# A change to a kernel

A Trainium2 kernel in raw Bass. Each change is traced through the code before it is run; then its result is given, and at the end why.

## The inputs

From the reference program:

~~~python
D_MODEL = 1024
BATCH = 1
SEQ = 256
DEPTH = 2
CTX_LEN = 256
GRID_W = 64
CHUNK = 64
CONV_W = 5
EPS = 1e-6
SSD_HEAD_DIM = 64
SSD_INNER = D_MODEL
SSD_HEADS = SSD_INNER // SSD_HEAD_DIM
SSD_GROUPS = 2
SSD_STATE = 128
SSD_CONV_DIM = SSD_INNER + 2 * SSD_GROUPS * SSD_STATE
GLA_HEADS = 4
GLA_KEY = D_MODEL // 2
GLA_VAL = D_MODEL
GLA_DK = GLA_KEY // GLA_HEADS
GLA_DV = GLA_VAL // GLA_HEADS
GLA_GATE_RANK = 16
GLA_GATE_NORM = 16.0
GDN_DK = 128
GDN_DV = 128
GDN_QK_HEADS = D_MODEL // GDN_DK
GDN_V_HEADS = 2 * GDN_QK_HEADS
GDN_KEY = GDN_QK_HEADS * GDN_DK
GDN_VAL = GDN_V_HEADS * GDN_DV
GDN_CONV_DIM = 2 * GDN_KEY + GDN_VAL
D_FF = ((8 * D_MODEL + 3 * 256 - 1) // (3 * 256)) * 256
EV_SPLITS = (SSD_INNER, SSD_CONV_DIM, SSD_HEADS, SSD_HEADS,
             GLA_KEY, GLA_KEY, GLA_VAL, GLA_VAL, GLA_GATE_RANK, GLA_GATE_RANK)
EV_IN = sum(EV_SPLITS)
EV_OUT = SSD_INNER + GLA_VAL
OD_IN = sum(OD_SPLITS)
OD_OUT = GDN_VAL
~~~

The reference program's inputs, by name, type and shape:

~~~text
x: float32 [1, 256, 1024]
c: float32 [1, 1024]
ctx: float32 [1, 256, 1024]
c_ctx: float32 [1024]
mod_w: float32 [2, 1024, 6144]
mod_b: float32 [2, 6144]
norm_mix: float32 [2, 1024]
norm_ffn: float32 [2, 1024]
ffn_w1: float32 [2, 1024, 2816]
ffn_w3: float32 [2, 1024, 2816]
ffn_w2: float32 [2, 2816, 1024]
ev_w_in: float32 [1, 1024, 5696]
ssd_conv_w: float32 [1, 5, 1536]
ssd_conv_b: float32 [1, 1536]
ssd_dt_bias: float32 [1, 2, 16]
ssd_a_log: float32 [1, 2, 16]
ssd_d: float32 [1, 16]
ssd_norm: float32 [1, 1024]
gla_gate_w: float32 [1, 2, 16, 512]
gla_gate_b: float32 [1, 2, 512]
gla_norm: float32 [1, 256]
ev_w_out: float32 [1, 2048, 1024]
od_w_in: float32 [1, 1024, 6208]
gdn_conv_w: float32 [1, 5, 4096]
gdn_dt_bias: float32 [1, 2, 16]
gdn_a_log: float32 [1, 2, 16]
gdn_norm: float32 [1, 128]
od_w_out: float32 [1, 2048, 1024]
final_norm: float32 [1024]
~~~

## The kernel

This version passes the check below. Parts that the changes do not touch are left out, as marked.

~~~python
from contextlib import ExitStack
import numpy as np
import concourse.bass as bass
from concourse import mybir
P = 128
F32 = mybir.dt.float32
ALU = mybir.AluOpType
ACT = mybir.ActivationFunctionType
AX_X = mybir.AxisListType.X
D = 1024
KC = D // P
CTX = 256
LAT = 256
T = CTX + LAT
TT = T // P
# ... lines 16 to 55 left out
NROW = 144
# ... lines 57 to 95 left out
def gdn_masks():
# ... lines 97 to 103 left out
    for ty in range(2):
        for h in range(2):
            d = h ^ ty
            rows = slice(64 * h, 64 * h + 64)
            out[rows, ty, rows] = beyond[d]
            out[rows, 2 + ty, rows] = incl[d]
            out[rows, 4 + ty, rows] = inner[d]
            out[rows, 6, 64 * ty:64 * ty + 64] = incl[d]
            out[rows, 7, 64 * ty:64 * ty + 64] = span[d]
    return out
MOD_FIRST = 4
# ... lines 115 to 121 stand in the diff
class Plan:
    def __init__(self):
        self.blocks = []
# ... lines 125 to 129 left out
    def block(self, stage, cols, kc, outs_end):
# ... lines 131 to 133 left out
        elif outs_end is None:
            self.n_rows += 1
            release = ("rows", self.n_rows)
# ... lines 137 to 182 left out
def pack_weights(w):
# ... lines 184 to 189 left out
    def wide(mat, c0, n, kcs=(KC,)):
# ... lines 191 to 252 left out
def backbone(nc, x_in, w_in, cols_in, rows_in, gate_in, const_in, out):
    plan = make_plan()
    ctx = ExitStack()
    with ctx:
# ... lines 257 to 266 left out
        rows = sb("rows", [1, NROW])
        mod = sb("mod", [P, 2, 48, 2])
        gain = sb("gain", [P, 2, 2, KC, 2])
        wide = sb("wide", [P, 3, T])
        small = sb("small", [P, 1024])
        gl_tmp = sb("gl_tmp", [P, T])
# ... lines 273 to 275 left out
        ws = sb("ws", [P, 9216])
        arena = sb("arena", [P, 20480])
        extra = sb("extra", [P, 3072])
        psum = ctx.enter_context(nc.psum_tensor("psum", [P, 8, 512], F32))
# ... lines 280 to 285 left out
        def area(where, start, *dims):
            n = int(np.prod(dims))
            a = where[:, start:start + n]
            assert start + n <= where.shape[1], (start, dims)
            names = "abcd"[:len(dims)]
            if len(dims) == 1:
                return a
            kw = {names[i]: dims[i] for i in range(len(dims) - 1)}
            return a.rearrange(f"p ({' '.join(names)}) -> p {' '.join(names)}", **kw)
# ... lines 295 to 361 left out
        b_lane = area(small, 896, 4, 32)
        g_state = area(ws, 0, 2, V_H, P)
        g_inv = (area(ws, 4096, 32, 64), area(ws, 6144, 32, 64))
        g_r = (area(ws, 8192, 4, P), area(extra, 2560, 4, P))
        g_vn = area(ws, 8704, 4, P)
# ... lines 367 to 372 left out
        homes = ((ws[:, 0:2048], ws[:, 2048:4096], ws[:, 6144:8192]),
                 (extra[:, 0:2048], ws[:, 2048:4096], ws[:, 0:2048]),
                 (ring[:, 0, :], ring[:, 1, :], ring[:, 2, :]),
                 (extra[:, 0:2048], ring[:, 1, :], ring[:, 2, :]))
        def u_flat(b):
            return homes[b][0]
# ... lines 379 to 389 stand in the diff
            return rs_k[:, i * T:(i + 1) * T] if i < 8 else rs_q[:, (i - 8) * LAT:(i - 7) * LAT]
        def l2_src(i):
            return k1[:, i] if i < 8 else q1[:, i - 8]
# ... lines 393 to 398 stand in the diff
            return d, k, h, TILE_AT[d][k]
        def tiles_done(p):
            return p // 4 * 2 + max(p % 4 - 2, 0)
# ... lines 402 to 419 left out
        def half_bank(b, hf):
            return ((4, 5), (7, 3), (0, 1), (0, 1))[b][hf]
# ... lines 422 to 436 left out
        SUMMED = 20
        MOD1_COPIED = {MOD1_SLOTS[m]: MOD1_EARLY + m // 2 for m in range(1, len(MOD1_SLOTS), 2)}
        MOD1_TAKEN = {i + 1: q for i, q in MOD1_COPIED.items()}
# ... lines 440 to 446 stand in the diff
            return ty, ab, 2 * s + ab, ty * 4 + 2 * s + ab
        def batch(b):
            s, ty = b // 2, b % 2
# ... lines 450 to 481 left out
        S = {n: sem(n) for n in """
            ab_ln ab_raw beta c_ready decay dt_ln dt_raw edge edge_sums eps_set final_ready gk
            gk_ln gk_raw gl_ready gla_att gla_exp gla_far gla_kdec gla_lv gla_masked gla_near gla_out
            gla_qk gla_scores gla_taken gla_zeroed h_ready hidden k_copied k_tok k_tok1 k_tr k_tr1 l2_ln l2_mul l2_rs
            l2_sq l2_sum merged gated_last mix_rs mix_transposed mixed banks_zeroed mod_columns mod_copied mod_rows mod_taken mod1_used rows_copied rows_spread rs scaled
            square square_used ssd_bc ssd_diag ssd_dt ssd_exp ssd_masked ssd_p ssd_pair ssd_r ssd_seg ssd_summed ssd_x ssd_y
            dt_copied dt_turned late_rows late_copied late_columns late_taken summed neg_eg beta_lanes inv_zeroed z_done z_taken z_ready
            """.split()}
        conv_sems = {stage: {n: sem(f"{n}_{stage}") for n in "conv padded silu tr tr_taken".split()}
                     for stage in ("xbc", "qkv")}
        s_masks = sem("gdn_masks_loaded")
# ... lines 493 to 499 stand in the diff
        def drained(eng, b):
            eng.wait_ge(s_drained[b % 4], b // 4 + 1)
        def in_order(eng, steps):
            counts = {}
            def own(ins, s):
                counts[id(s)] = counts.get(id(s), 0) + 1
                eng.wait_ge(s, counts[id(s)])
            def link(ins):
                own(ins.then_inc(steps, 1), steps)
# ... lines 509 to 523 left out
        def seg(s):
# ... lines 525 to 532 left out
        def _(sp):
# ... lines 534 to 536 left out
            sp.dma_start(rows[:, :], rows_in).then_inc(s_in, 16)
            sp.dma_start(const[:, 0:6, :], consts[:, 0:6, :]).then_inc(s_in, 16)
            sp.dma_start(const[:, NCONST - 1:NCONST, :], consts[:, NCONST - 1:NCONST, :]).then_inc(s_in, 16)
            for n, (ncol, kc, release) in enumerate(plan.blocks):
# ... lines 541 to 547 left out
                if n == out1:
# ... lines 549 to 555 left out
                    sp.wait_ge(G["inv"], 4)
# ... lines 557 to 559 left out
                if n >= FIRST + RING:
# ... lines 561 to 563 left out
                    else:
                        sp.wait_ge({"done": s_done, "used": s_used, "rows": S["late_rows"], "z": S["z_done"]}[kind], value)
# ... lines 566 to 573 left out
        def _(pe):
# ... lines 575 to 724 left out
            def mod1_half(m):
                q, half = MOD1_EARLY + m // 2, m % 2
                if m == 0:
                    pe.wait_ge(G["inv"], 2)
# ... lines 729 to 746 left out
            def norm_sum(tag, c):
                lo = NORMS[tag][2] * CTX
                pe.wait_ge(S["square"], NORM_AT[tag][0] * KC + c + 1)
                mm(psum[:, 5, lo:T], ones, wide[:, c % 2, lo:T], start=(c == 0), stop=(c == KC - 1)).then_inc(S["square_used"], 1)
# ... lines 751 to 760 left out
            def conv_stage(stage):
                C = conv_sems[stage]
                info = CONVS[stage]
                for g in range(info["tiles"] // 2):
                    src = lambda c, s=span(stage, 2 * g): hT[:, c, s]
# ... lines 766 to 781 left out
            def transpose_conv(stage, t):
# ... lines 783 to 787 left out
                src = dest if dest is not None else conv_out[:, n % 2]
# ... lines 789 to 1042 left out
            def l2_sums(p):
                for i in (2 * p, 2 * p + 1):
# ... lines 1045 to 1047 left out
                    mm(psum[:, 4 + i % 2, l2_span(i)], ones, wide[:, i % 2, l2_span(i)]).then_inc(S["l2_sum"], 1)
            def key_rows(h):
                if h < 2:
                    pe.wait_ge(G["mul"], 8)
# ... lines 1052 to 1063 left out
            def gdn():
                def item(b, nl):
# ... lines 1066 to 1069 left out
                    dec = decay_piece(n).rearrange("p (u y) -> p u y", y=64)
                    if n == 0:
                        pe.wait_ge(S["l2_ln"], 16)
                        pe.wait_ge(S["l2_mul"], 8)
                    elif n == 1:
                        pe.wait_ge(conv_sems["qkv"]["tr_taken"], 16)
                    elif n == 20:
                        pe.wait_ge(G["inv"], 3)
                    if n > 8:
                        pe.wait_ge(G["exp"], n)
                    elif 2 <= n < 8:
                        pe.wait_ge(G["exp"], n - 1)
                    pe.wait_ge(G["dec"], n + 1)
# ... lines 1083 to 1090 left out
                    last.then_inc(G["seg"], 1)
# ... lines 1092 to 1094 left out
                    if n > 8:
                        pe.wait_ge(G["mul"], n)
                    elif n >= 2:
                        pe.wait_ge(G["mul"], n - 1)
# ... lines 1099 to 1110 left out
                                last = mm(psum[halves(h), PB, 64 * q:64 * q + 64], k1[:, hq, at:at + 64], q1[:, hq, at - CTX:at - CTX + 64])
                    last.then_inc(G["kk"], 1)
                def off_diagonal_first(b, halves_of=(0, 1)):
# ... lines 1114 to 1126 stand in the diff
                    base_r = bases(b)[0]
                    pe.wait_ge(G["r_out"], b + 1)
                    for hf in halves_of:
                        pe.wait_ge(G["z_copied"], 2 * b + hf + 1)
                        for u in range(16):
# ... lines 1132 to 1138 stand in the diff
                                else:
                                    last = mm(psum[rows, half_bank(b, hf), cols_], ru, zu)
                        last.then_inc(G["off"], 1)
                def solve(i):
                    c, g = i // 4, i % 4
                    ty, ab, j, e = chunk(c)
                    if g == 0 and c % 2 == 0:
                        pe.wait_ge(G["inv"], c // 2 + 1)
# ... lines 1147 to 1154 left out
                    for v in range(4):
                        for h in range(2):
                            rows = halves(h)
# ... lines 1158 to 1178 left out
                def query_reads(i):
                    c, g = i // 4, i % 4
                    ty, ab, j, e = chunk(c)
                    if i == 16:
                        pe.wait_ge(S["l2_mul"], 16)
# ... lines 1184 to 1206 left out
                def outputs(i):
# ... lines 1208 to 1210 left out
                    pe.wait_ge(G["mask"], 4 if c < 6 else 8)
# ... lines 1212 to 1217 left out
                    for v in range(4):
                        for h in range(2):
                            rows = halves(h)
                            last = mm(psum[rows, out_bank(i), v * P:(v + 1) * P], att_unit(c // 2, 16 * ab + 4 * g + v)[rows], corrected(i)[rows, v, :])
# ... lines 1222 to 1233 left out
                        off_diagonal_first(0)
                off_diagonal_second(0)
                pe.wait_ge(S["k_tok1"], QK_H)
# ... lines 1237 to 1243 stand in the diff
                        outputs(i - 1)
                    if 3 <= i <= SUMMED:
                        reads(i + 1)
# ... lines 1247 to 1252 left out
                    if i in OFF_SECOND:
                        off_diagonal_second(OFF_SECOND[i], (0,))
                    if i in MOD1_TAKEN:
                        mod1_columns(MOD1_TAKEN[i])
                    for m in range(len(MOD1_SLOTS)):
                        if MOD1_SLOTS[m] == i:
# ... lines 1259 to 1264 stand in the diff
                        off_diagonal_second(OFF_SECOND[i], (1,))
                    if 15 <= i < 31:
                        query_reads(i + 1)
# ... lines 1268 to 1271 left out
            mm(psum[:, 7, 0:NROW], ones[0:1, :], rows[0:1, :]).then_inc(S["rows_spread"], 1)
# ... lines 1273 to 1314 left out
        def _(act):
            link, own = in_order(act, steps["act"])
            def f(o, i, func, **kw):
                return nc.scalar.activation(o, i, func, **kw)
            def load_tables(n):
                nc.scalar.add_instruction(mybir.InstLoadActFuncSet(name=nc.get_next_instruction_name(), ins=[], outs=[], act_func_set_id=n))
            def mod_copy(q):
                b = out_of("mod0", q)
                act.wait_ge(s_done, b + 1)
                f(mod_row[:, q * 512:(q + 1) * 512], psum[:, b % 4, :], ACT.Copy).then_inc(s_drained[b % 4], 1)
                act.wait_ge(s_drained[b % 4], b // 4 + 1)
            def late_copy(q):
# ... lines 1327 to 1329 left out
                own(f(late_row, psum[:, 4, :], ACT.Copy).then_inc(S["late_copied"], 1), S["late_copied"])
            def mod1_copy(q, bank):
# ... lines 1332 to 1334 left out
                own(f(mod_piece, psum[:, bank, :], ACT.Copy).then_inc(S["mod_copied"], 1), S["mod_copied"])
            def norm(tag):
# ... lines 1337 to 1343 left out
                for c in range(KC):
# ... lines 1345 to 1348 left out
                    own(f(wide[:, c % 2, lo:T], xT[:, c, lo:T], ACT.Square).then_inc(S["square"], 1), S["square"])
# ... lines 1350 to 1353 left out
                own(f(wide[:, 2, lo:T], wide[:, 2, lo:T], ACT.Exp, scale=-0.5).then_inc(S["rs"], 1), S["rs"])
# ... lines 1355 to 1363 left out
            def conv_stage(stage):
# ... lines 1365 to 1382 left out
                for t in range(n_tiles):
# ... lines 1384 to 1390 left out
                    f(raw[:, t % 2, s0:s1, PAD:PAD + CTX], psum[:, b % 4, s0 * CTX:T].rearrange("p (s t) -> p s t", t=CTX), ACT.Copy).then_inc(s_drained[b % 4], 1)
# ... lines 1392 to 1411 left out
            def z_copy(fill):
                act.wait_ge(S["z_done"], fill + 1)
                g, f_ = fill // 2, fill % 2
                own(f(z0[:, 2 * f_:2 * f_ + 2, g * CB:(g + 1) * CB], psum[:, 2 + fill % 2, :].rearrange("p (a b) -> p a b", a=2),
                      ACT.Copy).then_inc(S["z_taken"], 1), S["z_taken"])
# ... lines 1417 to 1447 left out
            def mixed(tag, n_tiles, at, scale, dest, width):
                for t in range(n_tiles):
                    act.wait_ge(S["mix_transposed"], MIX_AT[tag][0] + t + 1)
                    own(f(dest[:, at + t, :], psum[:, 6 + t % 2, 0:width], ACT.Copy, scale=scale(t)).then_inc(S["mixed"], 1), S["mixed"])
            def keys_and_queries():
                for t in range(8):
# ... lines 1454 to 1457 left out
                    f(q0[:, :, t] if t < 4 else k0[:, :, t - 4], psum[:, b % 4, :].rearrange("p (a b) -> p a b", b=P),
                      ACT.Copy, scale=GLA_DK ** -0.5 if t < 4 else 1.0).then_inc(s_drained[b % 4], 1)
                    act.wait_ge(s_drained[b % 4], b // 4 + 1)
            def gla():
# ... lines 1462 to 1498 left out
                def far_copy(p):
# ... lines 1500 to 1503 left out
                    own(f(att0[:, n % 2].rearrange("p a b -> p (a b)"), psum[:, 1, 256 * (j % 2):256 * (j % 2) + 256], ACT.Copy).then_inc(S["gla_far"], 1), S["gla_far"])
# ... lines 1505 to 1551 left out
            def l2_squares(p):
                for i in (2 * p, 2 * p + 1):
                    if i - 1 > 0:
                        act.wait_ge(S["l2_sum"], i - 1)
                    own(f(wide[:, i % 2, l2_span(i)], l2_src(i), ACT.Square).then_inc(S["l2_sq"], 1), S["l2_sq"])
            def l2_scales(first):
# ... lines 1558 to 1562 left out
                own(f(r, r, ACT.Exp, scale=-0.5, bias=eps_col[:, 1:2] if first else 0.0).then_inc(S["l2_rs"], 1), S["l2_rs"])
# ... lines 1564 to 1570 left out
            def gdn():
                def item(b, nl):
                    n, t = item_no(b, nl), nl % 4
                    PA = item_banks(n)[0]
                    act.wait_ge(G["seg"], n + 1)
# ... lines 1576 to 1579 left out
                    else:
                        ins = f(att_ctx[:, 8 * t:8 * t + 8, :], psum[:, PA, :].rearrange("p (a b) -> p a b", b=64), ACT.Exp)
                    own(ins.then_inc(G["exp"], 1), G["exp"])
# ... lines 1583 to 1596 stand in the diff
                    s, ty, e0 = batch(b)
                    y = g_inv[ty]
                    for hf in range(2):
                        act.wait_ge(G["off"], 2 * b + hf + 1)
                        for h in range(2):
                            d = h ^ ty
                            rows = slice(64 * h + 32 * d, 64 * h + 32 * d + 32)
                            at = 32 * (1 - d)
                            ins = f(y[rows, 16 * hf:16 * hf + 16, at:at + 32],
                                    psum[rows, half_bank(b, hf), :].rearrange("p (u c) -> p u c", c=32), ACT.Copy, scale=-1.0)
                    own(ins.then_inc(G["inv"], 1), G["inv"])
                def key_rows(h):
                    act.wait_ge(S["k_tr1"], h + 1)
                    own(f(k_tok1[:, :, h * P:(h + 1) * P], psum[:, 6 + h % 2, :].rearrange("p (a b) -> p a b", a=TT),
                          ACT.Copy).then_inc(S["k_tok1"], 1), S["k_tok1"])
# ... lines 1612 to 1655 left out
                def squares(c, g):
                    act.wait_ge(G["o_taken"], 4 * (c - 4) + g + 1)
                    ab = chunk(c)[1]
                    for v in range(4 * g, 4 * g + 4):
                        link(f(wide[:, 0, 0:P], o1[:, ab, v * P:(v + 1) * P], ACT.Square,
# ... lines 1661 to 1664 left out
                act.wait_ge(S["l2_mul"], 8)
# ... lines 1666 to 1672 left out
                gate(1)
                for g in range(2, 6):
                    gate(g)
# ... lines 1676 to 1694 stand in the diff
                        read_scaled(i + 1)
                    if slot_item(i):
# ... lines 1697 to 1702 stand in the diff
                    if i in OFF_SECOND:
                        inverse(OFF_SECOND[i], 1)
                    if i in OFF_TAKEN:
                        inverse_off(OFF_TAKEN[i])
# ... lines 1707 to 1726 left out
            for i in range(2):
# ... lines 1728 to 1731 left out
                f(dtT[:, half], psum[32:64, b % 4, 0:CTX], ACT.Copy).then_inc(s_drained[b % 4], 1)
                act.wait_ge(s_drained[b % 4], b // 4 + 1)
            own(f(stat[:, 0:1], stat[:, 0:1], ACT.Copy).then_inc(S["gl_ready"], 1), S["gl_ready"])
            own(f(stat[:, 1:2], stat[:, 1:2], ACT.Copy).then_inc(S["dt_copied"], 1), S["dt_copied"])
# ... lines 1736 to 1756 left out
        def _(dve):
            link, own = in_order(dve, steps["dve"])
            V = nc.vector
            def tt(o, a, b, op):
                return V.tensor_tensor(o, a, b, op)
# ... lines 1762 to 1767 left out
            def bc(a, axis, n):
                sh = list(a.shape)
                sh.insert(axis, n)
                return a.unsqueeze(axis).to_broadcast(sh)
# ... lines 1772 to 1780 left out
            def late_taken(q):
                at = 4 * (MOD_FIRST + q)
                dve.wait_ge(S["late_columns"], q + 1)
                own(tt(mod[:, 0, at:at + 4], psum[:, 5, 0:8].rearrange("p (a b) -> p a b", b=2),
                       bc(cl("mod_b", at, 4), 2, 2), ALU.add).then_inc(S["late_taken"], 1), S["late_taken"])
            def mod1_taken(q):
                dve.wait_ge(S["mod_columns"], q + 2)
                own(tt(mod[:, 1, 4 * q:4 * q + 4], psum[:, 7, 0:8].rearrange("p (a b) -> p a b", b=2),
                       bc(cl("mod_b", 48 + 4 * q, 4), 2, 2), ALU.add).then_inc(S["mod_taken"], 1), S["mod_taken"])
            def norm(tag):
                i, which, s_lo = NORMS[tag]
                dve.wait_ge(S["rs"], NORM_AT[tag][0] + 1)
                for c in range(KC):
                    for s in range(s_lo, 2):
                        x, r, h = xT[:, c, seg(s)], wide[:, 2, seg(s)], hT[:, c, seg(s)]
                        if tag == "fin":
                            own(stt(x, x, cl("final", c), r, ALU.mult, ALU.mult).then_inc(S["final_ready"], 1), S["final_ready"])
# ... lines 1798 to 1801 left out
                        own(stt(h, x, gain[:, i, which, c, s:s + 1], r, ALU.mult, ALU.mult).then_inc(S["scaled"], 1), S["scaled"])
            def l2_scaled(tiles):
                dve.wait_ge(S["l2_rs"], 1)
                for i in tiles:
                    a = l2_src(i)
                    own(tt(a, a, l2_rs(i), ALU.mult).then_inc(S["l2_mul"], 1), S["l2_mul"])
            def l2_taken(p):
                for i in (2 * p, 2 * p + 1):
                    dve.wait_ge(S["l2_sum"], i + 1)
                    own(copy(l2_rs(i), psum[:, 4 + i % 2, l2_span(i)]).then_inc(S["l2_ln"], 1), S["l2_ln"])
            def conv_stage(stage):
                C = conv_sems[stage]
                info = CONVS[stage]
                def evac(t):
# ... lines 1816 to 1819 left out
                    src = psum[:, 6 + n % 2, :].rearrange("p (a b) -> p a b", a=TT)
# ... lines 1821 to 1824 left out
                    own(copy(dest, src).then_inc(C["tr_taken"], 1), C["tr_taken"])
                own(V.memset(ws[:, 0:1040], 0.0).then_inc(C["padded"], 1), C["padded"])
                for t in range(info["tiles"]):
# ... lines 1828 to 1853 left out
                    if stage == "qkv" and t == 6:
                        dve.wait_ge(S["edge"], 2)
                        own(ts(neg_eg, eg, -1.0, None, ALU.mult).then_inc(S["neg_eg"], 1), S["neg_eg"])
# ... lines 1857 to 1863 left out
            def ssd():
# ... lines 1865 to 1870 left out
                for g in range(SSD_G):
                    for d in DIRS:
                        own(tt(g_mask[:, d, g], psum[:, g, :].rearrange("p (a b) -> p a b", a=TT), bc(upto_incl[d], 1, TT), ALU.mult).then_inc(S["ssd_masked"], 1), S["ssd_masked"])
# ... lines 1874 to 1877 left out
                def inputs(m):
                    d, k = m // 3, m % 3
                    j = TILE_AT[d][k]
                    own(tt(xw[m % 2], per_head(x0[:, j]), bc(edge[:, j, d * 16:d * 16 + 16], 2, SSD_P), ALU.mult).then_inc(S["ssd_x"], 1), S["ssd_x"])
                def scores(w):
# ... lines 1883 to 1890 left out
                    own(tt(p_seg[:, w % 2], e_seg[:, w % 2], g_dt[:, w % 2], ALU.mult).then_inc(S["ssd_p"], 1), S["ssd_p"])
                def add_diag(q):
# ... lines 1893 to 1895 left out
                    own(tt(y, y, psum[:, 6 + q % 2, :], ALU.add).then_inc(S["ssd_summed"], 1), S["ssd_summed"])
                def accumulate(v):
# ... lines 1898 to 1906 left out
                    if k == 3:
                        own(tt(y, y, ytmp, ALU.add).then_inc(S["ssd_y"], 1), S["ssd_y"])
# ... lines 1909 to 1912 left out
                    own(tt(st0[:, g], st0[:, g], psum[:, 0, :], ALU.add).then_inc(S["ssd_y"], 1), S["ssd_y"])
# ... lines 1914 to 1927 left out
                own(tt(y0, y0, z0, ALU.mult).then_inc(S["summed"], 1), S["summed"])
# ... lines 1929 to 1931 left out
                for t in range(8):
                    y = y0[:, :, t * P:(t + 1) * P]
                    own(tt(y, y, bc(group_rs[:, :, t // 4], 2, P), ALU.mult).then_inc(S["merged"], 1), S["merged"])
            def gate_taken(j):
                dve.wait_ge(S["gk_ln"], j + 1)
                own(stt(gk[:, j], psum[:, 4:6, :], 0.0, gtmp.rearrange("p (a b) -> p a b", a=2), ALU.min, ALU.subtract).then_inc(S["gk"], 1), S["gk"])
            def gla():
# ... lines 1939 to 1947 left out
                def weigh(p):
# ... lines 1949 to 1953 left out
                    for b in range(LEV):
                        n = 1 << b
                        o = e[:, b].rearrange("p h (k u i) -> p (h k) u i", u=2, i=n)
                        src = bass.AP(low.tensor, low.offset, [low.ap[0], [2 * n, P // n], [to_high + n, 2], [1, n]])
# ... lines 1958 to 1979 left out
                def attention(p):
# ... lines 1981 to 1983 left out
                    own(tt(near[:, :, 0:NEAR * 32], psum[:, 0, 0:2 * NEAR * 32].rearrange("p (h c) -> p h c", h=2),
                           bc(near_mask[d], 1, 2), ALU.mult).then_inc(S["gla_masked"], 1), S["gla_masked"])
                    if k % 2 == 0:
                        V.tensor_reduce(near[:, :, NEAR * 32:], near[:, :, 0:NEAR * 32].rearrange("p h (l c) -> p h c l", c=32), AX_X, ALU.add)
                    else:
                        if n > 0:
                            dve.wait_ge(S["gla_att"], n)
                        own(V.tensor_reduce(near_sum, near.rearrange("p h (l c) -> p h c l", c=32), AX_X, ALU.add).then_inc(S["gla_near"], 1), S["gla_near"])
                    if k < 3:
                        kd = kdec0[:, p % 3]
                        dve.wait_ge(S["gla_exp"], LEVEL_UNITS * (p + 1))
                        own(tt(kd, kd, k_tok0[:, j, h0 * P:(h0 + 2) * P], ALU.mult).then_inc(S["gla_kdec"], 1), S["gla_kdec"])
# ... lines 1996 to 1998 left out
                own(V.memset(psum[:, 1, :], 0.0).then_inc(S["gla_zeroed"], 1), S["gla_zeroed"])
# ... lines 2000 to 2036 left out
            def ffn(i):
                lo = i * CTX
                for g in range(D_FF // CB):
                    for ff in range(2):
# ... lines 2041 to 2044 left out
                        tt(hidden[:, t, lo:T], gate_act[:, t % 4, lo:T], psum[:, b % 4, lo:T], ALU.mult).then_inc(s_drained[b % 4], 1)
                        dve.wait_ge(s_drained[b % 4], b // 4 + 1)
                        own(ts(stat[:, 31:32], stat[:, 31:32], 0.0, None, ALU.mult).then_inc(S["hidden"], 1), S["hidden"])
                residual(f"dn{i}", i, 1)
            def gdn():
                def item(b, nl):
                    n, t = item_no(b, nl), nl % 4
                    PB, first = product_bank(n)
                    dve.wait_ge(G["exp"], n + 1)
                    dve.wait_ge(G["kk"], products_of(n))
                    if nl < 4:
                        u = u_flat(b)[:, 512 * t:512 * t + 512].rearrange("p (x v c) -> p x v c", v=2, c=32)
                        ins = tt(u, u, bc(psum[:, PB, first:first + 256].rearrange("p (x c) -> p x c", c=32), 2, 2), ALU.mult)
                    else:
                        for i in range(2):
                            a = att_half(b, t, i).rearrange("p (h v c) -> p h v c", v=2, c=64)
                            ins = tt(a, a, bc(psum[:, PB, 128 * i:128 * i + 128].rearrange("p (h c) -> p h c", c=64), 2, 2), ALU.mult)
                    own(ins.then_inc(G["mul"], 1), G["mul"])
                def to_lanes(b):
# ... lines 2064 to 2070 stand in the diff
                    for k in ks:
                        w = 32 - k
                        tmp = lane_tmp[:, 0:k * w].rearrange("p (r c) -> p r c", c=w)
                        link(tt(tmp, bc(lane_m[:, k, 0:k], 2, w), bc(lane_r[:, k, k:32], 1, k), ALU.mult))
                        link(tt(lane_r[:, 0:k, k:32], lane_r[:, 0:k, k:32], tmp, ALU.subtract))
                def from_lanes(b):
# ... lines 2077 to 2093 stand in the diff
                            stt(st, st, g_last[:, 1 ^ ty, e, v:v + 1], psum[:, BS[1], v % 4 * P:(v % 4 + 1) * P], ALU.mult, ALU.add)
                        dve.wait_ge(G["s_scaled"], i - 3)
                    for d in DIRS:
                        st = g_state[:, d, 4 * g:4 * g + 4, :].rearrange("p a b -> p (a b)")
                        if c == 0:
                            ins = copy(st, psum[:, BS[d], :])
                        elif d == 0:
                            ins = tt(st, st, psum[:, BS[d], :], ALU.add)
# ... lines 2102 to 2118 left out
                def collect_reads(i):
# ... lines 2120 to 2122 left out
                    for v in range(4):
                        at = (4 * g + v) * P
                        o = o1[:, ab, at:at + P]
                        ins = stt(o, psum[:, BQ, v * P:(v + 1) * P], eg[:, e, 4 * g + v:4 * g + v + 1], o, ALU.mult, ALU.add)
                    own(ins.then_inc(G["q_taken"], 1), G["q_taken"])
                def collect(i):
# ... lines 2129 to 2134 left out
                    own(tt(o, o, psum[:, out_bank(i), :], ALU.add).then_inc(G["o_taken"], 1), G["o_taken"])
                for nl in range(4):
                    item(0, nl)
                to_lanes(0)
# ... lines 2139 to 2148 stand in the diff
                        add_values(i + 1)
                    if i >= 24:
                        collect_reads(i)
                    if i in TO_LANES:
                        to_lanes(TO_LANES[i])
                    eliminate(*slot_steps(i))
# ... lines 2155 to 2170 left out
            own(V.memset(psum[:, 0:5, :], 0.0).then_inc(S["banks_zeroed"], 1), S["banks_zeroed"])
            link(V.memset(eps_col[:, 0:1], EPS))
            own(V.memset(eps_col[:, 1:2], float(np.log(GDN_DK ** -0.5))).then_inc(S["eps_set"], 1), S["eps_set"])
# ... lines 2174 to 2182 left out
            own(tt(dt, psum[:, 7, 0:128].rearrange("p (a b) -> p a b", a=TT), bc(row_bc[:, 0:32], 1, TT), ALU.add).then_inc(S["dt_raw"], 1), S["dt_raw"])
            dve.wait_ge(S["dt_ln"], 1)
            link(stt(dt, dt, 0.0, tmp128, ALU.max, ALU.add))
            own(stt(da, dt, -1.0, bc(a_exp[:, 0:32], 1, TT), ALU.mult, ALU.mult).then_inc(S["decay"], 1), S["decay"])
# ... lines 2187 to 2195 left out
            for ty in range(2):
                for h in range(2):
                    d, rows = h ^ ty, halves(h)
# ... lines 2199 to 2206 left out
            for ty in range(2):
                for h in range(2):
                    d, rows = h ^ ty, halves(h)
# ... lines 2210 to 2213 left out
            own(V.transpose(b_lane.rearrange("p a b -> p (a b)"), beta.rearrange("p a b -> p (a b)")).then_inc(S["beta_lanes"], 1), S["beta_lanes"])
# ... lines 2215 to 2221 left out
        def _(pool):
            link, own = in_order(pool, steps["pool"])
            G_ = nc.gpsimd
            def tt(o, a, b):
                return G_.tensor_tensor(o, a, b, ALU.mult)
            def bc(a, axis, n):
                sh = list(a.shape)
                sh.insert(axis, n)
                return a.unsqueeze(axis).to_broadcast(sh)
            pool.wait_ge(S["decay"], 1)
            pool.wait_ge(conv_sems["xbc"]["tr_taken"], 10)
            for u in range(32):
                w, d = u // 2, u % 2
                at = d * 16 + w % 4 * 4
                if u > 1:
                    pool.wait_ge(S["ssd_seg"], u - 1)
                own(tt(g_decay[:, d], bc(da[:, w // 4, at:at + 4], 2, P), bc(upto_incl[d], 1, 4)).then_inc(S["ssd_r"], 1), S["ssd_r"])
# ... lines 2239 to 2245 stand in the diff
                    link(G_.memset(lane_r_flat(b), 0.0))
                    own(G_.tensor_copy(lane_r_flat(b)[:, 0:1024:33], b_lane[:, 2 * ty + s]).then_inc(G["r_init"], 1), G["r_init"])
                def item(b, nl):
# ... lines 2249 to 2260 stand in the diff
                    pool.wait_ge(G["mul"], n + 1)
                    for i in range(2):
                        a = att_half(b, t, i).rearrange("p (u c) -> p u c", c=64)
                        ins = tt(a, a, bc(g_upto[ty], 1, 4))
                    own(ins.then_inc(G["mask"], 1), G["mask"])
# ... lines 2266 to 2268 left out
                item(0, 2)
                item(0, 3)
                pool.wait_ge(conv_sems["qkv"]["tr_taken"], 16)
# ... lines 2272 to 2291 stand in the diff
                        mask(*slot_item(i))
                pool.wait_ge(S["mix_rs"], 3)
                for g in range(4):
                    o = o1[:, 1, 4 * g * P:4 * (g + 1) * P]
                    link(tt(o, o, z1[:, 1, 4 * g * P:4 * (g + 1) * P]))
                    o = o.rearrange("p (a b) -> p a b", b=P)
                    own(tt(o, o, bc(stat[:, 16 + 4 * g:20 + 4 * g], 2, P)).then_inc(S["gated_last"], 1), S["gated_last"])
# ... lines 2299 to 2302 left out
def kernel(**inputs):
# ... lines 2304 to 2307 left out
    arrays = {"x": xT, "w": pack_weights(w), "cols": pack_columns(w), "rows": pack_rows(w),
# ... lines 2309 to 2317 left out
~~~

## The check

Each version is built for the chip and then run in the instruction-level simulator with its race detector on. The run must end, and the outputs must be finite and agree with the reference within bounds. A version can fail by a data race, a semaphore race, a deadlock, NaN or inf, wrong values, a read of memory that it has not written, or a refusal by the build. The simulator fills memory that was never written with NaN and refuses most reads of bytes that still belong to an earlier tile. The race detector takes semaphore waits and drains, with what follows from them, as order. Queue order serves between TensorE's matmuls and transposes, except in the row-tile case below; on another engine it does not order a compute instruction's write after an earlier compute instruction's read, whatever the distance. It also counts as data races, when nothing orders them, two engines on one PSUM bank and 32-partition quadrant, reads included; two matmuls from different row tiles of one tiling mode into one bank and quadrant; and two Pool instructions in which different Q7 cores both read or both write the same 16 partitions, the cores being counted from each operand's start partition. A wait on an engine's compute instruction covers its earlier compute instructions. Most reads of SBUF or PSUM bytes last written under another tensor's name are refused, padding included.

## Change 1, to the kernel above

~~~diff
--- before.py
+++ after.py
@@ -115,7 +115,7 @@
 LATE = 12 - MOD_FIRST
 FIRST = 2 * MOD_FIRST
 MOD1_EARLY = 4
-MOD1_SLOTS = (1, 2, 3, 4, 5, 6, 6, 7, 7, 8, 9, 10, 11, 12, 13, 14)
+MOD1_SLOTS = (4, 5, 6, 6, 7, 7, 8, 8, 9, 9, 10, 10, 11, 12, 13, 14)
 LATE_AT = {("xbc", 0): (0,), ("xbc", 1): (1,), ("xbc", 2): (2,), ("xbc", 3): (3,), ("xbc", 4): (4,), ("xbc", 5): (5,),
            ("small0", 0): (6,), ("qk0", 0): (7,), ("qk0", 1): (8,), ("qk0", 2): (9,), ("v0", 3): (10, 11),
            ("r0", 0): (12,), ("r0", 1): (13,), ("r0", 2): (14,), ("r0", 3): (15,)}
@@ -379,11 +379,19 @@
         def u_part(b):
             return u_flat(b).rearrange("p (a x u c) -> p a x u c", a=4, x=2, u=8)
         def lanes(b):
+            if b == 1:
+                return area(ws, 8192, 32, 32), area(extra, 2048, 32, 32)
             return area(homes[b][1], 0, 32, 32), area(homes[b][1], 1024, 32, 32)
         def lane_r_flat(b):
-            return homes[b][1][:, 1024:2048]
+            return extra[:, 2048:3072] if b == 1 else homes[b][1][:, 1024:2048]
         def bases(b):
+            if b == 1:
+                return area(ws, 8192, 32, 32), u_part(1)[:, :, 0]
             return area(homes[b][2], 0, 32, 32), area(homes[b][2], 1024, 32, 32)
+        def turned(b, m):
+            return bases(b)[1][:, m // 8, m % 8] if b == 1 else bases(b)[1][:, m]
+        def z_home(b, hf):
+            return extra[:, 2560:3072] if (b, hf) == (1, 1) else wide[:, 2 if b == 1 else 1 + hf, :]
         rs_k = arena[:, 16384:20480]
         rs_q = ws[:, 4096:6144]
         def l2_rs(i):
@@ -393,6 +401,7 @@
         def l2_span(i):
             return slice(0 if i < 8 else CTX, T)
         lane_tmp = gl_tmp[:, 0:256]
+        pool_tmp = gl_tmp[:, 256:512]
         att_ctx = v1[:, 0:2, :].rearrange("p a b -> p (a b)").rearrange("p (m l) -> p m l", l=64)
         def pair_at(p):
             d, k, h = p % 2, p // 2 % 4, p // 8 * 2
@@ -440,7 +449,7 @@
         assert len(MOD1_TAKEN) == len(MOD1_SLOTS) // 2
         OFF_FIRST = {12: 2, 20: 3}
         OFF_SECOND = {13: 2, 21: 3}
-        OFF_TAKEN = {0: 1, 14: 2, 22: 3}
+        OFF_TAKEN = {14: 2, 22: 3}
         def chunk(c):
             s, cc = c // 4, c % 4
             ty, ab = cc // 2, (0, 1, 1, 0)[cc]
@@ -493,7 +502,7 @@
         s_x = sem("stream_loaded")
         s_levels = sem("level_masks_loaded")
         G = {n: sem(f"gdn_{n}") for n in """
-            dec seg exp kk mul mask r_init t_out r_out z z_copied off inv diag
+            dec seg exp kk mul mask r_init laned eliminated t_out r_out z z_copied off inv diag
             ks r v_added x vs_taken vn_taken sd s s_scaled q q_scaled q_taken o o_taken
             """.split()}
         block = ctx.enter_context(nc.Block())
@@ -1114,13 +1123,12 @@
                     pe.wait_ge(G["t_out"], b + 1)
                     if b >= 2:
                         pe.wait_ge(G["mul"], item_no(b, 7) + 1)
-                    base_t = bases(b)[1]
                     for hf in halves_of:
                         for u in range(16):
                             m = 16 * hf + u
                             for p in (0, 64):
                                 last = mm(psum[p + 32:p + 64, half_bank(b, hf), 32 * u:32 * u + 32],
-                                          u_part(b)[p:p + 32, m // 8, 1, m % 8], base_t[p:p + 32, m])
+                                          u_part(b)[p:p + 32, m // 8, 1, m % 8], turned(b, m)[p:p + 32])
                         last.then_inc(G["z"], 1)
                 def off_diagonal_second(b, halves_of=(0, 1)):
                     s, ty, e0 = batch(b)
@@ -1132,7 +1140,7 @@
                             m = 16 * hf + u
                             for h in range(2):
                                 rows = slice(64 * h + 32, 64 * h + 64)
-                                zu, ru = wide[rows, 1 + hf, 32 * u:32 * u + 32], base_r[rows, m]
+                                zu, ru = z_home(b, hf)[rows, 32 * u:32 * u + 32], base_r[rows, m]
                                 cols_ = slice(32 * u, 32 * u + 32)
                                 if h ^ ty == 0:
                                     last = mm(psum[64 * h:64 * h + 32, half_bank(b, hf), cols_], zu, ru)
@@ -1237,7 +1245,6 @@
                 for g in range(4, 8):
                     drained(pe, out_of("z1", g))
                 off_diagonal_first(1)
-                off_diagonal_second(1)
                 for i in range(32):
                     solve(i)
                     if i > 16:
@@ -1259,6 +1266,8 @@
                             mod1_half(m)
                     if i < 28:
                         state_steps(i)
+                    if i == 0:
+                        off_diagonal_second(1)
                     if i in OFF_FIRST:
                         off_diagonal_first(OFF_FIRST[i], (1,))
                     if i in OFF_SECOND:
@@ -1583,14 +1592,19 @@
                 def z_copies(b):
                     for hf in range(2):
                         act.wait_ge(G["z"], 2 * b + hf + 1)
-                        own(f(wide[:, 1 + hf, :], psum[:, half_bank(b, hf), :], ACT.Copy).then_inc(G["z_copied"], 1), G["z_copied"])
+                        if b == 1:
+                            act.wait_ge(G["r_out"], 2)
+                        own(f(z_home(b, hf), psum[:, half_bank(b, hf), :], ACT.Copy).then_inc(G["z_copied"], 1), G["z_copied"])
                 def inverse(b, h):
                     s, ty, e0 = batch(b)
                     y = g_inv[ty]
                     src = bases(b)[h ^ ty]
                     for i in range(2):
                         rows = slice(64 * h + 32 * i, 64 * h + 32 * i + 32)
-                        ins = f(y[rows, :, 32 * i:32 * i + 32], src[rows], ACT.Copy)
+                        to = y[rows, :, 32 * i:32 * i + 32]
+                        if b == 1 and h ^ ty == 1:
+                            to = to.rearrange("p (a u) c -> p a u c", a=4)
+                        ins = f(to, src[rows], ACT.Copy)
                     if h == 1:
                         own(ins.then_inc(G["diag"], 1), G["diag"])
                 def inverse_off(b):
@@ -1676,19 +1690,14 @@
                     key_rows(2 * g - 4)
                     key_rows(2 * g - 3)
                 gate(6)
-                act.wait_ge(S["inv_zeroed"], 1)
                 act.wait_ge(G["r_out"], 1)
                 z_copies(0)
+                act.wait_ge(S["inv_zeroed"], 1)
                 inverse(0, 0)
                 inverse(0, 1)
                 gate(7)
+                inverse_off(0)
                 load_tables(LOG_EXP)
-                inverse_off(0)
-                act.wait_ge(S["inv_zeroed"], 2)
-                act.wait_ge(G["r_out"], 2)
-                z_copies(1)
-                inverse(1, 0)
-                inverse(1, 1)
                 for i in range(32):
                     take(i)
                     if 3 <= i < SUMMED - 1:
@@ -1697,6 +1706,16 @@
                         item(*slot_item(i))
                     if 4 <= i < 28:
                         scale_state(i)
+                    if i == 0:
+                        z_copies(1)
+                    if i == 1:
+                        act.wait_ge(S["inv_zeroed"], 2)
+                        act.wait_ge(G["r_out"], 2)
+                        inverse(1, 0)
+                    if i == 2:
+                        inverse(1, 1)
+                    if i == 3:
+                        inverse_off(1)
                     if i in OFF_FIRST:
                         z_copies(OFF_FIRST[i])
                         inverse(OFF_FIRST[i], 0)
@@ -2064,7 +2083,11 @@
                     s, ty, e0 = batch(b)
                     lane_m = lanes(b)[0]
                     link(V.transpose(lane_m.rearrange("p c r -> p (c r)"), u_part(b)[:, :, 0].rearrange("p a u c -> p c a u")))
-                    link(tt(lane_m, lane_m, bc(b_lane[:, 2 * ty + s], 1, 32), ALU.mult))
+                    ins = tt(lane_m, lane_m, bc(b_lane[:, 2 * ty + s], 1, 32), ALU.mult)
+                    if b == 1:
+                        own(ins.then_inc(G["laned"], 1), G["laned"])
+                        return
+                    link(ins)
                     dve.wait_ge(G["r_init"], b + 1)
                 def eliminate(b, ks):
                     lane_m, lane_r = lanes(b)
@@ -2077,17 +2100,19 @@
                     lane_r = lanes(b)[1]
                     base_r, base_t = bases(b)
                     if b == 1:
-                        dve.wait_ge(G["z"], 2)
+                        dve.wait_ge(G["eliminated"], 1)
                     elif b == 3:
                         dve.wait_ge(G["inv"], 3)
-                    own(V.transpose(base_t.rearrange("p m r -> p r m"), lane_r).then_inc(G["t_out"], 1), G["t_out"])
+                    if b == 1:
+                        ins = V.transpose(base_t.rearrange("p a u r -> p r a u"), lane_r)
+                    else:
+                        ins = V.transpose(base_t.rearrange("p m r -> p r m"), lane_r)
+                    own(ins.then_inc(G["t_out"], 1), G["t_out"])
                     own(V.transpose(base_r.rearrange("p m c -> p c m"), lane_r.rearrange("p r c -> p c r")).then_inc(G["r_out"], 1), G["r_out"])
                 def update(i):
                     c, g = i // 4, i % 4
                     ty, ab, j, e = chunk(c)
                     dve.wait_ge(G["sd"], i + 1)
-                    if i == 0:
-                        dve.wait_ge(G["diag"], 2)
                     if c > 0:
                         for v in range(4 * g, 4 * g + 4):
                             st = g_state[:, 1, v]
@@ -2139,10 +2164,12 @@
                 eliminate(0, range(31, 24, -1))
                 for nl in range(4):
                     item(1, nl)
+                to_lanes(1)
                 eliminate(0, range(24, 0, -1))
                 from_lanes(0)
-                to_lanes(1)
-                eliminate(1, range(31, 0, -1))
+                dve.wait_ge(S["l2_rs"], 2)
+                l2_scaled(range(8, 16))
+                own(V.memset(g_inv[0].rearrange("p a b -> p (a b)"), 0.0).then_inc(S["inv_zeroed"], 1), S["inv_zeroed"])
                 from_lanes(1)
                 for i in range(32):
                     if SUMMED - 1 <= i < 31:
@@ -2239,7 +2266,7 @@
             def gdn():
                 def lanes_init(b):
                     s, ty, e0 = batch(b)
-                    if b > 0:
+                    if b > 1:
                         pool.wait_ge(G["r_out"], b)
                     if b == 2:
                         pool.wait_ge(s_done, out_of("z1", 7) + 1)
@@ -2249,12 +2276,23 @@
                     s, ty, e0 = batch(b)
                     n, t = item_no(b, nl), nl % 4
                     if n in (8, 20):
-                        pool.wait_ge(G["off"], 4 if n == 8 else 6)
+                        pool.wait_ge(G["off"], 2 if n == 8 else 6)
                     if n >= 4:
                         pool.wait_ge(G["seg"], n - 1)
                     v = 8 * (t % 2)
                     own(tt(decay_piece(n).rearrange("p (u y) -> p u y", y=64), bc(das[:, e0 + t // 2, v:v + 8], 2, 64),
                            bc((g_span if nl < 4 else g_upto)[ty], 1, 8)).then_inc(G["dec"], 1), G["dec"])
+                def eliminate(b):
+                    lane_m, lane_r = lanes(b)
+                    for k in range(31, 0, -1):
+                        w = 32 - k
+                        tmp = pool_tmp[:, 0:k * w].rearrange("p (r c) -> p r c", c=w)
+                        link(tt(tmp, bc(lane_m[:, k, 0:k], 2, w), bc(lane_r[:, k, k:32], 1, k)))
+                        ins = G_.tensor_tensor(lane_r[:, 0:k, k:32], lane_r[:, 0:k, k:32], tmp, ALU.subtract)
+                        if k > 1:
+                            link(ins)
+                        else:
+                            own(ins.then_inc(G["eliminated"], 1), G["eliminated"])
                 def mask(b, nl):
                     s, ty, e0 = batch(b)
                     n, t = item_no(b, nl), nl % 4
@@ -2272,20 +2310,17 @@
                 lanes_init(0)
                 for nl in range(4):
                     item(1, nl)
-                pool.wait_ge(S["l2_mul"], 8)
-                pool.wait_ge(S["l2_rs"], 2)
-                for i in range(8, 16):
-                    a = l2_src(i)
-                    tt(a, a, l2_rs(i)).then_inc(S["l2_mul"], 1)
-                pool.wait_ge(S["l2_mul"], 16)
-                own(G_.memset(g_inv[0].rearrange("p a b -> p (a b)"), 0.0).then_inc(S["inv_zeroed"], 1), S["inv_zeroed"])
                 lanes_init(1)
-                pool.wait_ge(G["inv"], 1)
-                own(G_.memset(g_inv[1].rearrange("p a b -> p (a b)"), 0.0).then_inc(S["inv_zeroed"], 1), S["inv_zeroed"])
-                lanes_init(2)
+                pool.wait_ge(G["laned"], 1)
+                eliminate(1)
                 for i in range(32):
                     if slot_item(i):
                         item(*slot_item(i))
+                    if i == 0:
+                        pool.wait_ge(G["inv"], 1)
+                        G_.memset(g_inv[1].rearrange("p a b -> p (a b)"), 0.0).then_inc(S["inv_zeroed"], 1)
+                        pool.wait_ge(S["inv_zeroed"], 2)
+                        lanes_init(2)
                     if i in TO_LANES and i > 4:
                         lanes_init(TO_LANES[i])
                     if slot_item(i) and slot_item(i)[1] >= 4:
~~~

### Trace

1. The diff, in order.
- `MOD1_SLOTS` starts at 4 instead of 1.
- Batch 1: `lane_m` goes to ws[8192:9216], `lane_r` to extra[2048:3072], `base_r` over `lane_m`, and `base_t` into the x=0 half of u(1).
- New `turned` and `z_home`: batch 1's z goes to wide[:,2] and extra[2560:3072].
- `pool_tmp` is gl_tmp[256:512]. `OFF_TAKEN` loses key 0. New semaphores are `laned` and `eliminated`.
- PE: `off_diagonal_second(1)` moves into slot 0.
- ACT: `z_copies(1)`, `inverse(1,0)`, `inverse(1,1)` and `inverse_off(1)` move to slots 0, 1, 2 and 3; `inverse_off(0)` precedes the table load.
- DVE: hands elimination 1 to Pool, takes over q scaling and the g_inv[0] memset, and drops the waits on `diag` 2 and `z` 2.
- Pool: `eliminate(1)`, a lower `off` bound for item 8, and the g_inv[1] memset in slot 0.

2. MOD1 counts. The odd-m slots are 5,6,7,8,9,10,12,14: eight distinct keys, and the values q=4..11 come out once each. `MOD1_TAKEN` has keys 6..11,13,15, so `len(MOD1_TAKEN) == len(MOD1_SLOTS) // 2` is 8 == 8. At PE slot 6, columns of q=4 (copied in ACT slot 5) come before halves m=2,3. m=0 waits `G["inv"]` 2, which ACT now gives in slot 3; the first half is in slot 4. No cycle.

3. Elimination on Pool. `to_lanes(1)` transposes into ws[8192:9216], multiplies by beta and increments `laned`. Pool has initialised `lane_r`, and `own` waits on `r_init`. Then comes `pool.wait_ge(G["laned"], 1)`. k=31: w=1, product 31. k=16: w=16, product 256, which exactly fits `pool_tmp`. k=1: w=31, and `eliminated` is incremented. Each multiply and subtract is linked, so every read-after-write and write-after-read has a wait. All operands start at partition 0 with the same core mapping, all are SBUF, and both ops are elementwise. The arithmetic is the DVE version's.

4. `from_lanes(1)`: could it overwrite unread data? It waits `eliminated` 1, so Pool's reads of ws[8192:9216] are over. base_t overwrites u(1)'s x=0 part, whose reader was the DVE transpose behind `link`. The output is [P,32,4,8] with r, a, u steps of 1, 512 and 32; three free dimensions fit. The input has 32x32, the same count, and `to_lanes` already pairs a flattened output with a four-dimensional input. Block column m = 8a+u gives base_t[c, a, u, r], and `turned(1, m)` picks m//8, m%8. The x=1 operand is untouched. Values agree.

5. z for batch 1. `z_home(1,1)` lies over the upper half of lane_r. Its last reader is the second DVE transpose; `act.wait_ge(G["r_out"], 2)` precedes the copy. wide[:,2] was read by `off_diagonal_second(0)`, and ACT has passed `off` 2 in `inverse_off(0)`. PE waits `z_copied` 3 and 4 before reading, and reads the same homes.

6. Item 8 now waits `off` 2 only. Does its decay piece share wide[:,2] with z? `decay_piece` is left out. The bound 2 is right if pieces stay in wide[:,0:2], and moving hf=1 to `extra` fits that layout, but the printed lines do not prove it.

7. l2 queries. DVE waits `l2_rs` 2, scales tiles 8..15 with `own` counting `l2_mul` 9..16, then memsets g_inv[0] over rs_q. The reads are complete by those waits. The items that read `q1` on PE used to be ordered through Pool; now PE passes `t_out` 2 in `off_diagonal_first(1)`, and DVE raises it after `l2_mul` 16. That closes the moved dependency.

8. `inv_zeroed`: DVE makes 1. ACT waits 1, then produces `inv` 1. Pool waits `inv` 1 before memsetting g_inv[1] (old bases(0)) and making 2. The increments are ordered, so no wait can be met by the wrong one. bases(0)'s readers, ACT `inverse(0)` and both PE off-diagonal stages, lie before `inv` 1.

9. Dropped `diag` 2 in `update(0)`: g_state is ws[0:4096], where old bases(1) and lanes(1) lay. Now only u(0) and lanes(0) were there. PE's u(0) reads precede its `sd` 1 in order, and DVE's lane reads are owned. The dropped `z` 2 guarded u(0) likewise and is not needed.

10. base_r(1) in ws[8192:9216] against g_r[0] and g_vn. It is live until PE slot 0 and ACT slot 2. Reads start with `reads(i + 1)` at i=3, and ACT `read_scaled(4)` follows `inverse(1,1)`, whose `own` covers ACT's reads; waiting on PE's reads(4) would cover PE's earlier second stage, since matmuls complete in order. `take(0)` writing g_vn would be fatal, but its body is left out; unscaled corrected values are seen only in `outputs`, from i>16.

11. Banks 7 and 3 hold z(1) and then the products until ACT slot 3. Before, the result was held until ACT slot 0 with PE running solve, item and state of slot 0 and solve and item of slot 1, ahead of the `inv` 2 wait at m=0. Those users therefore avoid both banks or have unseen waits. New exposure is PE in the state step of slot 1, slots 2, 3 and early 4, chiefly reads(4) and reads(5), formerly behind that wait. Their bank is left out. If it were 3, the PE write would race with `inverse_off(1)`. Nothing printed decides it.

12. Cycles. PE slot 0 needs ACT `z_copies(1)`, after take(0) and item 8. take(0) needs solve(0) and `inv` 1, already given. Item 8 needs Pool, which needs `eliminate(1)` and `off` 2. ACT slot 1 needs Pool's second memset, which adds only `inv` 1 to Pool's earlier waits. No loop appears.

13. `inverse(1,0)`: h^ty = 1 takes base_t as [32,4,8,32], and `to` splits 32 into 4x8 to match; `inverse(1,1)` takes base_r flat. Shapes are legal. In `inverse(1,1)`, `own` on `diag` covers both halves.

14. Weighing: every printed handoff closes. The riskiest new access is z_home(1,1) over lane_r, closed by `act.wait_ge(G["r_out"], 2)`. What remains is a possible race on bank 3 or on wide, both in unseen lines. The forecast is a pass, with a data race as the main alternative.

Verdict before the run: it passes the check (chance of passing: 66 in 100).

### Result

The version passed the check.

## Why change 1 passed

A near version failed with a data race:

~~~text
RaceCondition: Single-core race (core 0)
WRITE(extra_sb) without proper synchronization with prior op READ(extra_sb) which is DVE instruction #926, but this WRITE is only synchronized with DVE instructions through #925.
Prior Instruction I-12435 : DVE StreamTranspose wait:S[gdn_t_out]>=2 out=[dt.float32@ws_sb_set+8192:[[9216, 128], [1, 32], [32, 32]]] in=[dt.float32@extra_sb_set+2048:[[3072, 128], [1, 32], [32, 32]]]  update:S[gdn_r_out]++1
Current Instruction I-9424 : ACT Activation wait:S[gdn_z]>=4 out=[dt.float32@extra_sb_set+2560:[[3072, 128], [1, 512]]] in=[dt.float32@psum_set+1536:[[4096, 128], [1, 512]], 0, 1, 0] func=ActivationFunctionType.Copy  update:S[gdn_z_copied]++1
~~~

From that version to this one:

~~~diff
--- before.py
+++ after.py
@@ -1593,4 +1593,6 @@
                     for hf in range(2):
                         act.wait_ge(G["z"], 2 * b + hf + 1)
+                        if b == 1:
+                            act.wait_ge(G["r_out"], 2)
                         own(f(z_home(b, hf), psum[:, half_bank(b, hf), :], ACT.Copy).then_inc(G["z_copied"], 1), G["z_copied"])
                 def inverse(b, h):
~~~

The tightest reuse is batch 1's second z half. `z_home(1, 1)` is `extra[:, 2560:3072]`, the upper half of batch 1's `lane_r` in `extra[:, 2048:3072]`. `from_lanes(1)` reads `lane_r` twice: the first transpose raises `t_out`, the second `r_out`. PE's first off-diagonal product needs only `t_out` 2, so the `z` wait orders ACT after the first transpose and not after the second.

The near version lacked `act.wait_ge(G["r_out"], 2)` in `z_copies`. Its message names that pair: the DVE StreamTranspose reading extra at 2048 and raising `gdn_r_out` (#926), and the ACT copy writing extra at 2560 after `gdn_z` 4, synchronized only through #925. The passing version waits `r_out` 2 before either batch-1 copy, so the read is complete.

The later `act.wait_ge(G["r_out"], 2)` in ACT slot 1 would be too late. In the kernel before the change, z(1) went to `wide` and `lane_r` lay in `ws`; an `r_out` 2 wait also stood before `z_copies(1)`.

Deciding rule, from the check's text and the message: a write after another engine's read needs a semaphore wait covering that read, and a wait on a compute instruction covers it and its engine's earlier compute instructions, not later ones. The overview page likewise says engines synchronize only through semaphores.

On a chip. No chip run of this version is shown, and a pass in the simulator leaves that open.

The trace in hindsight. Step 5 decided it: it placed `z_home(1,1)` over the upper half of `lane_r`, named the second DVE transpose as last reader and closed it with `r_out` 2. Step 10 omits that `g_r[1]` also occupies `extra[:, 2560:3072]`. Steps 6, 10, 11 and 12 lean on left-out lines: `decay_piece`, `take` and the banks of `reads`. The pass settles, for the simulator only, the doubts about `wide` and bank 3; step 14's possible race is not in this version.

To carry over. When a copy's destination is moved onto a buffer read by several instructions of another engine, find the last of those reads and check that the writer's waits cover that one. A chain through an earlier read's semaphore leaves the later read uncovered.
